# A change to a kernel

A Trainium2 kernel in raw Bass. Each change is traced through the code before it is run; then its result is given, and at the end why.

## The inputs

From the reference program:

~~~python
D_MODEL = 2048
BATCH = 1
SEQ = 256
DEPTH = 2
DEC_BATCH = 8
DEC_SEQ = 8
PAST_LEN = 2048
PAGE_SIZE = 128
N_A = DEPTH // 2
N_B = DEPTH - N_A
CONV_CH = D_MODEL
CONV_W = 3
N_HEADS = 16
N_KV = 4
GRP = N_HEADS // N_KV
HEAD_DIM = D_MODEL // N_HEADS
N_BRANCH = 3
BLK = 64
N_SEL = 16
WINDOW = 512
Q_BLK = 64
ROPE_THETA = 10000.0
EPS = 1e-6
NEG = -1e30
FORCE = 1e3
kernel_name = 'yoco_shortconv_nsa_step'
_drawn_inputs = setup_inputs
def setup_inputs(seed: int = 0) -> dict:
    key = jax.random.key(seed)
    ks = jax.random.split(key, 18)
    n_pages = PAST_LEN // PAGE_SIZE
    n_used = DEC_BATCH * n_pages
    n_pool = n_used + max(1, n_used // 4)
    win_buf = min(WINDOW, PAST_LEN)
    HD = N_HEADS * HEAD_DIM
    def nrm(k, shape, scale=1.0):
        return jax.random.normal(k, shape, jnp.float32) * scale
    return {
        'x_prompt': nrm(ks[0], (BATCH, SEQ, D_MODEL)),
        'x_sample': nrm(ks[1], (DEC_BATCH, DEC_SEQ, D_MODEL)),
        'state_conv': nrm(ks[2], (N_A, DEC_BATCH, CONV_W - 1, CONV_CH)),
        'cache_kv': nrm(ks[3], (n_pool, PAGE_SIZE, 4, N_KV, HEAD_DIM)),
        'state_win': nrm(ks[4], (DEC_BATCH, win_buf, 2, N_KV, HEAD_DIM)),
        'page_table': jax.random.permutation(ks[5], n_pool)[:n_used].reshape(DEC_BATCH, n_pages).astype(jnp.int32),
        'g_a': 1.0 + nrm(ks[6], (N_A, D_MODEL), 0.02),
        'w_in_a': nrm(ks[7], (N_A, D_MODEL, 4 * CONV_CH), D_MODEL ** -0.5),
        'conv_w': nrm(ks[8], (N_A, CONV_W, CONV_CH), CONV_W ** -0.5),
        'w_out_a': nrm(ks[9], (N_A, CONV_CH, D_MODEL), CONV_CH ** -0.5),
        'g_kv': 1.0 + nrm(ks[10], (D_MODEL,), 0.02),
        'w_kv': nrm(ks[11], (D_MODEL, N_BRANCH * 2 * N_KV * HEAD_DIM), D_MODEL ** -0.5),
        'g_k': 1.0 + nrm(ks[12], (N_BRANCH, HEAD_DIM), 0.02),
        'w_cmp': (1.0 + nrm(ks[13], (BLK, 2, N_KV), 0.1)) / BLK,
        'g_b': 1.0 + nrm(ks[14], (N_B, D_MODEL), 0.02),
        'w_qz': nrm(ks[15], (N_B, D_MODEL, 4 * HD + N_BRANCH * N_HEADS), D_MODEL ** -0.5),
        'g_q': 1.0 + nrm(ks[16], (N_B, HEAD_DIM), 0.02),
        'w_out_b': nrm(ks[17], (N_B, HD, D_MODEL), HD ** -0.5),
    }
def setup_inputs(seed=0):
    import zlib
    import numpy as np
    out = dict(_drawn_inputs(seed))
    spreads = {}
    factors = {'cache_kv': 3.613, 'g_kv': 2.858, 'g_k': 4.137, 'w_cmp': 8.0, 'g_b': 8.0, 'g_q': 8.0}
    for name, (base, spread) in spreads.items():
        noise = np.random.default_rng([zlib.crc32(name.encode()), seed]).standard_normal(out[name].shape)
        drawn = base * np.exp(spread * noise) if base else spread * noise
        out[name] = __import__('jax').numpy.asarray(drawn.astype(out[name].dtype))
    for name, factor in factors.items():
        out[name] = (out[name] * factor).astype(out[name].dtype)
    return out
~~~

## The kernel

This version passes the check below. Parts that the changes do not touch are left out, as marked.

~~~python
from contextlib import ExitStack
import numpy as np
import concourse.bass as bass
import concourse.mybir as mybir
F32 = mybir.dt.float32
FR = mybir.dt.float32r
BF16 = mybir.dt.bfloat16
I32 = mybir.dt.int32
ACT = mybir.ActivationFunctionType
ALU = mybir.AluOpType
AX = mybir.AxisListType
P = 128
D = 2048
KT = D // P
NP = 256
B, T = 8, 8
NS = B * T
NT = NP + NS
H, G = 16, 4
HD = 128
PAST, PAGE, BLK, WIN = 2048, 128, 64, 512
N_SEL = 16
NPG = PAST // PAGE
NBK = PAST // BLK
# ... lines 25 to 30 left out
UNIT = 256
GATES = 3 * H
WS = 4
WSZ = KT // 4 * UNIT
GK = 2
# ... lines 36 to 38 left out
HALF = KT // 2 // GK
ZS = 2
CS = 2
CPG = 4
# ... lines 43 to 46 left out
TOK = ((0, P), (P, P), (NP, NS))
class Chain:
    def __init__(self, eng, sem):
        self.eng, self.sem, self.base, self.n = eng, sem, 0, 0
    def __call__(self, ins):
        self.n += 1
        ins.then_inc(self.sem, 1)
        self.eng.wait_ge(self.sem, self.base + self.n)
    def enter(self, i, per):
        self.start, self.per = self.base + self.n, per
        self.base, self.n = i * per + self.start, 0
    def leave(self, trips):
        assert self.n == self.per, (self.n, self.per)
        self.base, self.n = self.start + trips * self.per, 0
# ... lines 61 to 69 left out
KEY_USE = (0, 2, 4, 8, 10)
VWIN_USE, VSEL_USE, V_USES = 6, 12, 20
def build(nc, ins, consts, outs, scratch):
# ... lines 73 to 76 left out
    with ExitStack() as ctx:
        def sem(name):
            return ctx.enter_context(nc.semaphore(name))
        ps = ctx.enter_context(nc.psum_tensor("ps", [P, 8, 512], F32))
# ... lines 81 to 94 left out
        kcT, vcN = sb("kcT", B, P), sb("vcN", B, HD)
        WRING = 7168
        wring = sb("wring", WRING)
        w_hi, w_lo = sb("w_hi", HS, GK, UNIT, dt=FR), sb("w_lo", HS, GK, UNIT, dt=FR)
        hn_hi, hn_lo = sb("hn_hi", KT, NT, dt=FR), sb("hn_lo", KT, NT, dt=FR)
        as_f32 = lambda a: a.bitcast(F32)
        BIG = 30480
        big = sb("big", BIG)
        class Region:
            def __init__(self, lo, hi):
                self.at, self.hi = lo, hi
            def take(self, *shape):
                n = int(np.prod(shape))
                v = big[:, self.at:self.at + n]
                self.at += n
                assert self.at <= self.hi, ("region", self.at, self.hi)
# ... lines 111 to 114 left out
        kc = lambda a: a.rearrange("p (k c) -> p k c", c=UNIT)
# ... lines 116 to 121 left out
        XLO = BIG - KT * NT
        xT = big[:, XLO:BIG].rearrange("p (k t) -> p k t", k=KT)
        rstd = big[:, XLO - NT:XLO]
        keep = Region(0, BIG)
        qS = keep.take(B, H * T)
        qP = keep.take(H, NP)
        kTs = keep.take(2, G, NT)
        vts = keep.take(2, 3, G * HD)
        pcK = keep.take(G, PBK)
        pcV = keep.take(G, HD)
        tmp = Region(keep.at, XLO - NT)
        kro = tmp.take(G, NT)
        vto, kto = tmp.take(3, 3, G * HD), tmp.take(3, 3, G * HD)
        HEADS = tmp.at
        raw, sq, rs, kn, ra = (tmp.take(2, NT) for _ in range(5))
        wgt = wring[:, WS * WSZ:WS * WSZ + KT * GATES].rearrange("p (k c) -> p k c", c=GATES)
        wg_hi, wg_lo = (w[:].rearrange("p h k c -> p (h k c)")[:, 0:KT * GATES].rearrange("p (k c) -> p k c", c=GATES)
                        for w in (w_hi, w_lo))
        hnf_b = [big[:, a:a + 2 * NT].rearrange("p (k t) -> p k t", t=NT) for a in range(HEADS, HEADS + 8 * NT, 2 * NT)]
        gd = kro[:, 0, :]
        early = Region(0, XLO - NT)
        yT = early.take(KT, NT)
        pgs = early.take(CS, CPG, 2 * G * HD)
        pg = [pgs[:, s] for s in range(CS)]
        xin = big[:, KT * NT:KT * NT + 3 * D].rearrange("p (t d) -> p t d", t=3)
        cpad = early.take(2, NP + 2)
        spad = early.take(2, B, T + 2)
        csb = early.take(2, NT)
        ssum = big[:, early.at:early.at + 4 * NT].rearrange("p (q t) -> p q t", q=4)
        ez, bc = (early.take(2, NT) for _ in range(2))
        stT = early.take(KT, 2 * B)
        cso = early.take(KT, 2 + 2 * B)
        kcs = early.take(HD)
        xsq = early.take(KT, NT)
# ... lines 156 to 159 left out
        hnf = [early.take(GK, NT) for _ in range(4)]
        main = Region(keep.at, BIG)
        zS = main.take(3, H, NS)
        oS = main.take(3, B, H * T)
        LATE = main.at
        KTb = main.take(G, 512)
        Pp = KTb.rearrange("p g k -> p (g k)")[:, 0:4 * 384].rearrange("p (a q) -> p a q", a=4)
        S = main.take(WIN + NS + PAST + NS)
# ... lines 168 to 174 left out
        vst = main.take(2, 2, HD)
        pvst = main.take(HD)
        qst = main.take(2, NP)
        qSb = main.take(H * T)
        vcst, kcst = main.take(HD), main.take(P)
        msb = main.take(P)
        pcm, psc, bmask = main.take(P), main.take(NBK), main.take(NBK)
        pcT = main.take(H * T)
        pcTp = main.take(2, NP)
        pcs = main.take(4, PBK)
        stat = main.take(64)
        otmp = main.take(2, NP)
        vslot.append(main.take(2, VSZ // 2))
        late = Region(LATE, XLO)
        oTs = late.take(H, NS)
        oadd = late.take(H, NS)
        xst = [late.take(2, NT) for _ in range(2)]
        ysb = [late.take(3, UNIT) for _ in range(2)]
# ... lines 193 to 199 stand in the diff
        vec_full, vec_out = sem("vec_full"), sem("vec_out")
        sq_out, sum_out, sum_full, var_out, sd_out, hn_out = (sem(n) for n in (
            "sq_out", "sum_out", "sum_full", "var_out", "sd_out", "hn_out"))
        w_full, w_used = [sem(f"w_full{s}") for s in range(WS)], sem("w_used")
        wait_carrier = sem("wait_carrier")
        hi_out, split_out, hn_raw, hn_hid = sem("hi_out"), sem("split_out"), sem("hn_raw"), sem("hn_hid")
        z_full = [sem(f"z_full{s}") for s in range(ZS)]
        v_full, v_used = [sem(f"v_full{s}") for s in range(VS)], sem("v_used")
        pg_full, pg_used = [sem(f"pg_full{s}") for s in range(CS)], sem("pg_used")
        c_out, h_used, e_out, zc_used, b_used, y_out = (sem(n) for n in (
            "c_out", "h_used", "e_out", "zc_used", "b_used", "y_out"))
        kc_out, vc_out = sem("kc_out"), sem("vc_out")
        kct_full, kct_out = sem("kct_full"), sem("kct_out")
        cs_full, cs_out = sem("cs_full"), sem("cs_out")
        x1_out = sem("x1_out")
        dchain, achain = sem("dchain"), sem("achain")
        cs_store, x1_store, kv_store, wcopy = (sem(n) for n in ("cs_store", "x1_store", "kv_store", "wcopy"))
# ... lines 217 to 222 stand in the diff
        st_sample, st_prompt = sem("st_sample"), sem("st_prompt")
        t_full, t_free = sem("t_full"), sem("t_free")
        s_full, s_free, m_full, m_free = sem("s_full"), sem("s_free"), sem("m_full"), sem("m_free")
        ze_out, zu_free = sem("ze_out"), sem("zu_free")
        cexp_in, cexp_out, wexp_in, wexp_out, sexp_in, sexp_out, pexp_in, pexp_out = (sem(n) for n in (
            "cexp_in", "cexp_out", "wexp_in", "wexp_out", "sexp_in", "sexp_out", "pexp_in", "pexp_out"))
        p_ready, rank_out, pp_ready, os_full = sem("p_ready"), sem("rank_out"), sem("pp_ready"), sem("os_full")
        x1_back = sem("x1_back")
        ots_out, x2_out, y_full, y_free = sem("ots_out"), sem("x2_out"), sem("y_full"), sem("y_free")
        y_stored = [sem("y_stored0"), sem("y_stored1")]
        U_MIX, U_KV, U_QUERY, U_OUT = 64, 80, 104, 120
        G_Z = U_OUT * HALF
        ZG = 3 * KT // GK
        G_OUT = G_Z + B * ZG
        HDALL = H * HD
        def wload(sp, w, half, col, use, n):
            col = sp.snap(col)
            for q in range(2):
                s, row = (2 * n + q) % WS, (2 * half + q) * D // 4
                sp.wait_ge(split_out, use * HALF + GPS * (q + 1))
                sp.sem_inc(wait_carrier, 1)
                sp.dma_start(slot[s], w[row:row + D // 4, bass.ds(col, UNIT)]
                             .rearrange("(k p) c -> p k c", p=P)).then_inc(w_full[s], 16)
        def empty_t(eng, copy, n, i):
            kind, c, g = T_USES[n]
            bank = 4 + n % 2
# ... lines 249 to 251 left out
            four = ps[:, bank, :].rearrange("p (a q) -> p a q", a=4)
            if kind == "keys":
                ins = copy(KTb[:, g, :], ps[:, bank, :])
            elif kind in ("probs_win", "probs_sel"):
                ins = copy(PT[c % 2], four)
            elif kind == "probs_new":
                ins = copy(PTn[0:NS, 0, :], ps[0:NS, bank, 0:P])
            elif kind == "prompt":
                ins = copy(Pp[:, :, c * P:(c + 1) * P], four)
            else:
                ins = copy(pcTp[0:PBK], ps[0:PBK, bank, :].rearrange("p (t q) -> p t q", t=2))
            ins.then_inc(t_free, 1)
        NORM_A, MIXED, NORM_KV, NORM_B, GATED = range(1, 6)
        RAWS = (NORM_A, NORM_KV, NORM_B)
        PIECES = KT // GK
        piece = lambda q: slice(GK * q, GK * q + GK)
        def normed(buf):
            return lambda q: [((slice(None), piece(q)), buf[q % len(buf)])]
        def mixed(q):
            return [((slice(None), piece(q)), yT[:, piece(q)])]
        def gated(q):
            return [((slice(None), piece(q), slice(0, NP)), qP[:, piece(q)]),
# ... lines 274 to 278 left out
        def _(sp):
            sp.dma_start(ident[:], consts["ident"]).then_inc(x_in[0], 16)
            for half in range(2):
                cols = slice(half * D // 2, (half + 1) * D // 2)
                for tt, (t0, n) in enumerate(TOK[:2]):
                    sp.dma_start(xin[:, tt, cols], x_prompt[0, t0:t0 + n, cols]).then_inc(x_in[half], 16)
                sp.dma_start(xin[0:NS, 2, cols], x_sample.rearrange("b t d -> (b t) d")[:, cols]).then_inc(x_in[half], 16)
# ... lines 286 to 303 left out
            def conv_step(i, first):
                for n in range(8):
                    quarter, half = (1, 2, 3, 0)[n // 2], n % 2
                    if not (first and n < 2):
                        wload(sp, w_in_a[0], half, i * UNIT + quarter * D, i * 8 + n, n)
                    if first and n == 0:
                        sp.wait_ge(tp_full, KT)
# ... lines 311 to 324 left out
            def window_copy(b):
                sp.dma_start(win_s[bass.ds(b, 1), 0:WIN - T].rearrange("o l c g d -> o (l c g d)"),
                             state_win[bass.ds(b, 1), T:WIN].rearrange("o l c g d -> o (l c g d)")).then_inc(wcopy, 16)
            sp.dma_start(wgt, w_qz[0, :, 4 * HDALL:4 * HDALL + GATES].rearrange("(k p) c -> p k c", p=P)).then_inc(wg_in, 16)
# ... lines 329 to 337 left out
            def zload(i, use):
                u, kk, s = use // 8, use % 8, use % ZS
                col = sp.snap(i * UNIT + (1 + u) * HDALL)
                sp.wait_ge(split_out, i * ZG + (G_Z + WS * GPS - ZS + use + 1))
                sp.dma_start(zslot[s], w_qz[0, kk * GK * P:(kk + 1) * GK * P, bass.ds(col, UNIT)]
                             .rearrange("(k p) c -> p k c", p=P)).then_inc(z_full[s], 16)
            def vload(i, use, first, window, chunk, part, which):
# ... lines 345 to 353 left out
                for k in range(2):
                    j = 4 * chunk + 2 * part + k
                    if window:
                        src = state_win[bass.ds(i, 1), j * P:(j + 1) * P, which].rearrange("o l g d -> (o l) (g d)")
                    else:
                        page = sp.value_load(ptab[0:1, bass.ds(i * NPG + j, 1)], min_val=0, max_val=cache_kv.shape[0] - 1)
                        src = cache_kv[bass.ds(page, 1), :, 2 + which].rearrange("o l g d -> (o l) (g d)")
                    srcs.append(src)
                sp.wait_ge(v_used, i * V_USES + use + 1)
# ... lines 363 to 392 left out
            with sp.Fori(1, B) as i:
                main_step(i, False)
            def out_load(i, n, first):
                if first and n == 2:
                    sp.wait_ge(ots_out, 4)
                    sp.dma_start(xT, x1_dram.rearrange("p (k t) -> p k t", k=KT)).then_inc(x1_back, 16)
                for q in range(2):
                    s, row, col = (2 * n + q) % WS, (2 * (n % 2) + q) * D // 4, i * 4 * UNIT + n // 2 * UNIT
# ... lines 401 to 404 left out
                    elif not first or n > 1:
                        sp.wait_ge(split_out, G_OUT + (i * 8 + n) * HALF + GPS * (q + 1))
                    sp.dma_start(slot[s], w_out_b[0, row:row + D // 4, col:col + UNIT]
# ... lines 408 to 412 left out
            sp.wait_ge(cs_store, 32)
            sp.wait_ge(x1_store, 16)
            sp.wait_ge(kv_store, 16 * 12)
            for q in y_stored:
                sp.wait_ge(q, 32 * 4)
        @block.gpsimd
        def _(pool):
            pool.sem_inc(split_out, WS * GPS)
            pool.sem_inc(w_used, HS)
            pool.sem_inc(pg_used, CS)
            pool.sem_inc(x1_out, 2)
# ... lines 424 to 429 stand in the diff
            pool.sem_inc(m_free, 1)
            for count in (zc_used, b_used, kc_out, vc_out, kct_out, zu_free, m_full, kcp_out, kt_full, h_used, y_out, rope_out):
                pool.sem_inc(count, 1)
            nc.gpsimd.memset(w8[:], 0.0).then_inc(w2_zero, 1)
            def rest_of(g, raw, h):
                pool.wait_ge(hi_out, g + 1)
                nc.gpsimd.tensor_tensor(w_lo[:, h], raw, as_f32(w_hi[:, h]), ALU.subtract).then_inc(split_out, 1)
            def split(g, raw, h):
                pool.wait_ge(w_used, g + 1)
                pool.sem_inc(wait_carrier, 1)
                nc.gpsimd.tensor_scalar(w_hi[:, h], raw, 1.0, 0.0, ALU.mult, ALU.add).then_inc(hi_out, 1)
                rest_of(g, raw, h)
            def rests(lo, hi):
                with pool.Fori(lo * HALF // (WS * GPS), hi * HALF // (WS * GPS)) as j:
                    for g in range(WS * GPS):
                        rest_of(j * (WS * GPS) + g, slot[g // GPS][:, g % GPS * GK:(g % GPS + 1) * GK, :], g % HS)
            rests(0, U_QUERY)
            pool.wait_ge(wg_out, 1)
            nc.gpsimd.tensor_tensor(wg_lo, wgt, as_f32(wg_hi), ALU.subtract).then_inc(wg_out, 1)
            rests(U_QUERY, U_OUT)
# ... lines 450 to 452 left out
            def stage_sample(i):
                nc.gpsimd.tensor_copy(vcst, vcN[:, bass.ds(i, 1)].rearrange("p o d -> p (o d)")).then_inc(st_sample, 1)
                nc.gpsimd.tensor_copy(kcst, kcT[:, bass.ds(i, 1)].rearrange("p o n -> p (o n)")).then_inc(st_sample, 1)
                nc.gpsimd.tensor_copy(qSb, qS[:, bass.ds(i, 1), :].rearrange("p o c -> p (o c)")).then_inc(st_sample, 1)
            def step(i, more):
                pool.wait_ge(m_full, i * NMU + 1)
                nc.gpsimd.tensor_copy(qst, qP[:, bass.ds(i * 2, 2), :]).then_inc(st_prompt, 1)
                for br in range(2):
                    nc.gpsimd.tensor_copy(vst[:, br], vts[:, br, 0:2, bass.ds(i // 2 * HD, HD)]).then_inc(st_prompt, 1)
                nc.gpsimd.tensor_copy(pvst[0:PBK, :], pcV[0:PBK, bass.ds(i // 2, 1), :].rearrange("p o d -> p (o d)")).then_inc(st_prompt, 1)
# ... lines 463 to 487 left out
        def _(pe):
            def mm(out, lhsT, rhs, start=True, stop=True, **kw):
                return nc.tensor.matmul(out, lhsT, rhs, start=start, stop=stop, **kw)
            def tr(out, in_):
                n = in_.shape[0]
                return nc.tensor.transpose(out, in_, ident[0:n, 0:n])
            for kt in range(KT):
                if kt % 8 == 0:
                    pe.wait_ge(x_in[kt // 8], 64)
                if kt >= 8:
                    pe.wait_ge((tpd_free, tpa_free)[kt % 2], (kt - 8) // 2 + 1)
# ... lines 499 to 504 left out
            tr(ps[:, 0, 0:100], vecs[0:100, :]).then_inc(vec_full, 1)
# ... lines 506 to 514 left out
            def products(out, w, x, start, stop):
                (wh, wl), (xh, xl) = w, x
                mm(out, wh, xh, start=start, stop=False, skip_group_check=True)
                mm(out, wh, xl, start=False, stop=False, skip_group_check=True)
                return mm(out, wl, xh, start=False, stop=stop, skip_group_check=True)
            def granule(g, k, c):
                return w_hi[:, g % HS, k, c], w_lo[:, g % HS, k, c]
            def split_wait(g):
                pe.wait_ge(split_out, g + (WS * GPS + 1))
            def half_unit(g0, bank, half, filled=0, aside=None):
                for g in range(HALF):
                    split_wait(g0 + g)
                    if filled:
                        pe.wait_ge(hn_out, PIECES * (filled - 1) + HALF * half + g + 1)
                    for t in range(2):
                        for k in range(GK):
                            kt = half * 8 + g * GK + k
                            last = products(ps[:, bank + t, 0:NT], granule(g, k, slice(t * P, (t + 1) * P)),
                                            (hn_hi[:, kt, :], hn_lo[:, kt, :]), kt == 0, kt == KT - 1)
                    last.then_inc(w_used, 1)
                    if g == 1 and aside:
                        aside()
            with pe.Fori(0, B) as i:
                for n in range(8):
                    u, half = n // 2, n % 2
                    if half == 0:
# ... lines 541 to 548 left out
                    half_unit(i * 32 + n * HALF, 2 * (u % 2), half, NORM_A if u == 0 else 0)
                    if half == 0:
# ... lines 551 to 556 left out
                        for k in range(CPG):
                            at = NBK - 2 - (PAGE // BLK) * (q * CPG + k)
                            for c in range(2):
                                for g in range(G):
                                    last = mm(ps[32 * g:32 * g + 32, 6 + c, 0:HD], w8[:, c, g, at:at + NBK],
                                              pg[q % CS][:, k, (c * G + g) * HD:(c * G + g + 1) * HD],
                                              start=q == 0 and k == 0, stop=q == GROUPS - 1 and k == CPG - 1, skip_group_check=True)
                        last.then_inc(pg_used, 1)
                    if n == 7:
                        pe.wait_ge(kc_out, i + 1 + 1)
                        pe.wait_ge(kct_out, i + 1)
                        tr(ps[:, 5, 0:P], kcs).then_inc(kct_full, 1)
            with pe.Fori(0, 2) as i:
                for n in range(8):
                    u, half = n // 2, n % 2
                    if half == 0:
                        pe.wait_ge(x1_out, i * 4 + u + 1)
                    half_unit(i * 32 + (U_MIX + n) * HALF, 2 * (u % 2), half, MIXED if u == 0 else 0)
            sum_partitions(2, 4)
            pe.wait_ge(y_out, B + 1)
            pe.wait_ge(kct_out, B + 1)
            for n in range(4):
                if n == 3:
                    pe.wait_ge(x1_out, 2 + 8)
                for k in range(4):
                    last = tr(ps[0:18, CS_BANKS[n], k * P:(k + 1) * P], cso[:, 4 * n + k, :])
                last.then_inc(cs_full, 1)
            def head_sums(q):
# ... lines 585 to 622 stand in the diff
                if kt % GK == 0:
                    pe.wait_ge(hn_out, PIECES * (NORM_B - 1) + kt // GK + 1)
                last = products(ps[0:GATES, 5, 0:NT], (wg_hi[:, kt, :], wg_lo[:, kt, :]), (hn_hi[:, kt, :], hn_lo[:, kt, :]),
                                kt == 0, kt == KT - 1)
# ... lines 627 to 633 stand in the diff
                        last = mm(ps[:, 6 + c, g * PBK + 2 * tt:g * PBK + 2 * tt + 2], src[:, 0, tt, g * HD:(g + 1) * HD], w2[:, c, g, :])
            last.then_inc(pc_full, 1)
            pe.wait_ge(ge_out, 1)
            with pe.Fori(0, 2) as i:
                for n in range(8):
                    u, half = n // 2, n % 2
                    if half == 0:
                        pe.wait_ge(sqr_out, i * 4 + 6 + u + 1)
                    half_unit(i * 32 + (U_QUERY + n) * HALF, 2 * (u % 2), half, NORM_B if u == 0 else 0,
                              (lambda: head_sums(i * 4 + 6 + u - 1)) if half == 0 and u >= 1 else None)
                head_sums(i * 4 + 6 + 3)
            pe.wait_ge(pc_out, 2)
            for g in range(G):
                last = tr(ps[0:PBK, 6, g * HD:(g + 1) * HD], pcvT[:, g, :])
            last.then_inc(pv_full, 1)
            pe.wait_ge(hv_out, 14)
            with pe.Fori(0, B) as i:
# ... lines 651 to 661 left out
                def z_part(part):
# ... lines 663 to 665 left out
                    split_wait(i * ZG + (G_Z + part))
                    for t in range(2):
                        for k in range(GK):
                            kt = kk * GK + k
                            last = products(ps[:, 2 * (u % 2) + t, 0:NT], granule(part, k, slice(t * P, (t + 1) * P)),
                                            (hn_hi[:, kt, :], hn_lo[:, kt, :]), kt == 0, kt == KT - 1)
                    last.then_inc(w_used, 1)
                def keys(c, g):
                    for h in range(2):
                        use = KEY_USE[c] + h
                        if g == 0:
                            pe.wait_ge(v_full[use % VS], i * (32 * V_USES // VS) + 32 * (use // VS + 1))
                    bank = t_bank()
                    for p in range(4):
                        last = tr(ps[:, bank, p * P:(p + 1) * P], vslot[(KEY_USE[c] + p // 2) % VS][:, p % 2, g * HD:(g + 1) * HD])
# ... lines 681 to 691 left out
                def pv(use, probs, start, last_chunk=False):
                    for p in range(4):
# ... lines 694 to 696 left out
                        if p % 2 == 0:
                            pe.wait_ge(v_full[s], i * (32 * V_USES // VS) + 32 * ((use + p // 2) // VS + 1))
# ... lines 699 to 715 left out
                for g in range(G):
# ... lines 717 to 733 left out
                    if g == 2:
                        m_bank(3)
                        tr(ps[:, 7, 0:P], pcm).then_inc(m_full, 1)
# ... lines 737 to 746 left out
                bank = t_bank()
# ... lines 748 to 750 left out
                tr(ps[0:NS, 7, 0:P], S[:, WN:WN + NS]).then_inc(m_full, 1)
# ... lines 752 to 771 left out
                for c in range(5):
                    if c < 4:
                        pe.wait_ge(sexp_out, i * 5 + (c + 1 if c < 3 else 5))
                    bank = t_bank(c == 4)
# ... lines 776 to 790 left out
                for c, (kt, qt) in enumerate(((0, 0), (0, 1), (1, 1))):
                    pe.wait_ge(pp_ready, i * 3 + qt + 1)
                    bank = t_bank()
# ... lines 794 to 797 left out
                bank = t_bank()
# ... lines 799 to 844 left out
        def _(dve):
            v = nc.vector
            link = Chain(dve, dchain)
            v.memset(cpad[:, :, 0:2], 0.0)
            for kt in range(0, KT, 2):
                dve.wait_ge(tp_full, kt + 1)
                v.tensor_copy(xT[:, kt, :], ps[:, kt % 8, 0:NT]).then_inc(tpd_free, 1)
# ... lines 852 to 854 left out
            v.tensor_copy(stT.rearrange("p k c -> p (k c)"), ps[:, 1, 0:2 * B * KT]).then_inc(vec_out, 1)
# ... lines 856 to 872 left out
            def sum_squares(n, q):
                dve.wait_ge(sq_out, 4 * (n - 1) + q + 1)
                v.tensor_reduce(ssum[:, bass.ds(q, 1), :].rearrange("p o t -> p (o t)"),
                                xsq[:, bass.ds(q * 4, 4), :].rearrange("p k t -> p t k"), AX.X, ALU.add).then_inc(sum_out, 1)
            def norm(n, bank, gcol, filling):
                dve.wait_ge(sum_full, n)
                v.tensor_scalar(rstd, ps[:, bank, 0:NT], 1.0 / D, EPS, ALU.mult, ALU.add).then_inc(var_out, 1)
# ... lines 880 to 895 left out
            with dve.Fori(0, B) as i:
                link.enter(i, 6)
                done = lambda u: dve.wait_ge(w_used, (i * 8 + (1 + 2 * u + 2)) * HALF)
# ... lines 899 to 911 left out
                for w in range(3):
                    for t in range(2):
                        tap = vecT[:, bass.ds(i * 2 + (48 + w * KT + t), 1)]
# ... lines 915 to 920 left out
                    link(ins)
                done(2)
                dve.wait_ge(e_out, i + 1)
                link(v.tensor_scalar(ez, ez, 1.0, None, ALU.add))
                link(v.reciprocal(ez, ez))
# ... lines 926 to 928 left out
                v.tensor_copy(kcs, ps[:, 6, 0:HD]).then_inc(kc_out, 1)
# ... lines 930 to 934 left out
                v.tensor_tensor(yT[:, bass.ds(i * 2, 2), :], bc, ez, ALU.mult).then_inc(y_out, 1)
                dve.wait_ge(kct_full, i + 1)
                v.tensor_copy(kcT[:, bass.ds(i, 1)].rearrange("p o n -> p (o n)"), ps[:, 5, 0:P]).then_inc(kct_out, 1)
            link.leave(B)
            for q in range(PIECES):
                rest(q, MIXED, mixed)
            with dve.Fori(0, 2) as i:
                for u in range(4):
                    dve.wait_ge(w_used, (i * 8 + (1 + U_MIX + 2 * u + 2)) * HALF)
                    x = xT[:, bass.ds(i * 8 + 2 * u, 2), :]
# ... lines 945 to 947 left out
            norm(2, 4, KT, NORM_KV)
            def head_norm(q, gain, outs_, before):
                dve.wait_ge(hs_full, q + 1)
                v.tensor_scalar(rs, ps[:, 4:6, 0:NT], 1.0 / HD, EPS, ALU.mult, ALU.add).then_inc(hv_out, 1)
                dve.wait_ge(hsd_out, q + 1)
                link(v.reciprocal(rs, rs))
                v.scalar_tensor_tensor(out=kn, in0=raw, scalar=gain, in1=rs, op0=ALU.mult, op1=ALU.mult).then_inc(kn_out, 1)
                dve.wait_ge(kn_out, q + 1)
                two = lambda a: a.unsqueeze(1).to_broadcast([a.shape[0], 2, NT])
                v.tensor_tensor(ra, kn, two(cosT[:]), ALU.mult)
                v.tensor_tensor(rs[0:64], kn[64:128], two(sinT[64:128]), ALU.mult)
                link(v.tensor_tensor(rs[64:128], kn[0:64], two(sinT[0:64]), ALU.mult))
                before()
                for o, sel in outs_[:-1]:
                    v.tensor_tensor(o, sel(ra), sel(rs), ALU.add)
# ... lines 963 to 983 stand in the diff
            dve.wait_ge(ge_out, 1)
            v.tensor_scalar(gd[0:GATES], gd[0:GATES], 1.0, None, ALU.add).then_inc(gd_out, 1)
            with dve.Fori(0, 2) as i:
                link.enter(i, 8)
                for u in range(4):
                    h = i * 8 + 2 * u
                    outs_ = [(qP[:, bass.ds(h, 2), :], lambda a: a[:, :, 0:NP])]
                    for t in range(2):
                        outs_.append((qS[:, :, bass.ds((h + t) * T, T)],
                                      lambda a, t=t: a[:, t, NP:NT].rearrange("p (b s) -> p b s", b=B)))
                    head_norm(i * 4 + 6 + u, vecT[:, 99:100], outs_, lambda: None)
            link.leave(2)
# ... lines 996 to 1002 left out
            with dve.Fori(0, B) as i:
                link.enter(i, PER_MAIN)
# ... lines 1005 to 1009 left out
                def negmax(a, src):
                    link(v.tensor_reduce(st(a), src, AX.X, ALU.max, negate=True))
                    return v.tensor_scalar(st(a), st(a), SCALE, None, ALU.mult)
                def normalise(a, probs):
                    link(v.reciprocal(st(a + 2), st(a + 1)))
                    return v.tensor_scalar(probs, probs, st(a + 2), None, ALU.mult)
                def output(n, br, total):
                    link(v.reciprocal(total, total))
                    dve.wait_ge(m_full, i * NMU + n + 1)
                    v.tensor_scalar(oS[:, br, bass.ds(i, 1), :].rearrange("p o c -> p (o c)"), ps[:, 7, 0:HD], total, None, ALU.mult).then_inc(m_free, 1)
                def z_unit(u):
# ... lines 1021 to 1024 left out
                    link(v.reciprocal(ezm, ezm))
                    bank = 2 * (u % 2)
                    v.tensor_tensor(zgP[:, u], ezm[:, :, 0:NP], ps[:, bank:bank + 2, 0:NP], ALU.mult)
                    v.tensor_tensor(zS[:, u, bass.ds(i * 2, 2), :], ezm[:, :, NP:NT], ps[:, bank:bank + 2, NP:NT], ALU.mult).then_inc(zu_free, 1)
# ... lines 1029 to 1077 left out
                def prompt_scores(qt, t):
                    s_wait(CHUNKS + 2 * qt + t)
                    bank = ps[:, 6, :].rearrange("p (a k) -> p a k", a=2)
# ... lines 1081 to 1147 left out
            for u in range(8):
                dve.wait_ge(w_used, HS + G_OUT + 2 * HALF * (u + 1))
# ... lines 1150 to 1153 left out
        def _(act):
            s = nc.scalar
            link = Chain(act, achain)
            for kt in range(1, KT, 2):
                act.wait_ge(tp_full, kt + 1)
                s.copy(xT[:, kt, :], ps[:, kt % 8, 0:NT]).then_inc(tpa_free, 1)
            def lead_w(i, before, lo, hi):
                for g in range(lo, hi):
                    if g % GPS == 0:
                        act.wait_ge(w_full[g // GPS % WS], i * (16 * 32 // (WS * GPS)) + 16 * ((before + g) // (WS * GPS) + 1))
                    act.wait_ge(w_used, i * 32 + (before + g + 1))
                    s.copy(w_hi[:, g % HS], slot[g // GPS % WS][:, g % GPS * GK:(g % GPS + 1) * GK, :]).then_inc(hi_out, 1)
            def lead(n, src, ready=None, beside=lambda q: None):
                for q in range(PIECES):
                    if ready:
                        act.wait_ge(*ready(q))
                    for d, x in src(q):
                        ins = s.copy(hn_hi[d], x)
# ... lines 1172 to 1175 left out
            def square(q):
                s.activation(xsq[:, bass.ds(q * 4, 4), :], xT[:, bass.ds(q * 4, 4), :], ACT.Square).then_inc(sq_out, 1)
# ... lines 1178 to 1184 left out
            lead_w(0, 0, 0, HS)
            norm(1)
            lead(NORM_A, normed(hnf), raws(NORM_A))
            with act.Fori(0, B) as i:
                lead_w(i, 0, HS, 12)
                act.wait_ge(w_used, (i * 8 + (1 + 2)) * HALF)
                act.wait_ge(w2_done, 2)
                act.wait_ge(h_used, i + 1)
                s.copy(csb, ps[:, 0:2, 0:NT]).then_inc(c_out, 1)
                lead_w(i, 0, 12, 28)
                act.wait_ge(w_used, (i * 8 + (1 + 6)) * HALF)
                act.wait_ge(y_out, i + 1)
                s.activation(ez, ps[:, 0:2, 0:NT], ACT.Exp, scale=-1.0).then_inc(e_out, 1)
                lead_w(i, 0, 28, 32 + HS)
                act.wait_ge(pg_used, i * GROUPS + (CS + GROUPS))
                s.copy(vcN[:, bass.ds(i, 1)].rearrange("p o d -> p (o d)"), ps[:, 7, 0:HD]).then_inc(vc_out, 1)
            act.wait_ge(w_used, HS + U_MIX * HALF)
            lead(MIXED, mixed, lambda q: (y_out, q + 2))
            with act.Fori(0, 2) as i:
                at = U_MIX * HALF
                lead_w(i, at, HS, 20)
                act.wait_ge(x1_out, i * 4 + 4)
                square(i * 2)
                lead_w(i, at, 20, 32 + HS)
                act.wait_ge(x1_out, i * 4 + 6)
                square(i * 2 + 1)
            norm(2)
            at = U_KV * HALF
            lead(NORM_KV, normed(hnf), raws(NORM_KV), lambda q: lead_w(0, at, q + 2, q + 3) if q >= 2 else None)
            for n in range(4):
                act.wait_ge(cs_full, n + 1)
                s.copy(crow[0:18, n * 512:(n + 1) * 512], ps[0:18, CS_BANKS[n], :]).then_inc(cs_out, 1)
            act.wait_ge(cs_out, 4)
# ... lines 1218 to 1228 stand in the diff
                act.wait_ge(hv_out, q + 1)
# ... lines 1230 to 1246 stand in the diff
                s.copy(kTs[:, bass.ds(i // 2, 1)].rearrange("p o g t -> p (o g) t"), kro).then_inc(kcp_out, 1)
            act.wait_ge(wg_in, 16)
            act.wait_ge(w_used, HS + U_QUERY * HALF)
            s.copy(wg_hi, wgt).then_inc(wg_out, 1)
            lead(NORM_B, normed(hnf_b), raws(NORM_B))
            act.wait_ge(g_full, 1)
# ... lines 1253 to 1259 stand in the diff
                for c, src in ((0, kto), (1, vto)):
                    if br < 2:
                        dp = rows_p[0, :, 2 * br + c].rearrange("(t p) g d -> p t (g d)", p=P)
                        ds_ = rows_s[:, :, 2 * br + c].rearrange("b t g d -> (b t) (g d)")
                        act.dma_start(dp, src[:, br, 0:2, :]).then_inc(kv_store, 16)
                        act.dma_start(ds_, src[0:NS, br, 2, :]).then_inc(kv_store, 16)
                    else:
                        dp = win_p[0, :, c].rearrange("(t p) g d -> p t (g d)", p=P)
                        act.dma_start(dp, src[:, br, 0:2, :]).then_inc(kv_store, 16)
                        act.dma_start(win_s[:, WIN - T:WIN, c].rearrange("b t g d -> b t (g d)"), src[0:NS, br, 2, :]).then_inc(kv_store, 16)
            for i in range(2):
                at, last = U_QUERY * HALF, i == 1
                lead_w(i, at, HS, 12)
                if i == 0:
# ... lines 1274 to 1280 stand in the diff
            act.wait_ge(kv_store, 16 * 12)
            act.wait_ge(rope_out, 15)
            act.wait_ge(gates_out, 16)
            act.wait_ge(x1_store, 16)
            act.wait_ge(vts_out, 2)
            with act.Fori(0, B) as i:
                st = lambda a, n=1: stat[:, a:a + n]
                def empty(lo, hi):
                    for n in range(lo, hi):
                        if T_USES[n][0] == "probs_win":
                            act.wait_ge(rank_out, i + 1)
                        empty_t(act, s.copy, n, i)
                def exp_z(u):
                    act.wait_ge(w_used, i * ZG + (HS + G_Z + 8 * u + 8))
                    act.wait_ge(zu_free, i * 3 + u + 1)
                    s.activation(ezm, ps[:, 2 * (u % 2):2 * (u % 2) + 2, 0:NT], ACT.Exp, scale=-1.0).then_inc(ze_out, 1)
                def exp_prompt(qt, lo=0, hi=4):
                    act.wait_ge(pexp_in, i * 3 + qt + 1)
                    for a in range(lo, hi):
                        x = Sp[:, qt, a, 0:(qt + 1) * P]
                        ins = s.activation(x, x, ACT.Exp, bias=st(16 + 4 * qt + a), scale=SCALE, accum_out=st(24 + 4 * qt + a))
# ... lines 1302 to 1305 left out
                s.activation(pcm, msb, ACT.Exp, bias=st(0), scale=SCALE, accum_out=st(1)).then_inc(cexp_out, 1)
                empty(1, 5)
                act.wait_ge(wexp_in, i + 1)
                s.activation(S[:, 0:WIN + NS], S[:, 0:WIN + NS], ACT.Exp, bias=st(3), scale=SCALE, accum_out=st(4)).then_inc(wexp_out, 1)
# ... lines 1310 to 1315 left out
                for c in range(5):
                    x = S[:, SL + c * 512:min(SL + (c + 1) * 512, SN + NS)]
                    s.activation(x, x, ACT.Exp, bias=st(6), scale=SCALE, accum_out=st(SSUM + c)).then_inc(sexp_out, 1)
# ... lines 1319 to 1327 left out
                s.activation(pcs, pcs, ACT.Exp, scale=SCALE).then_inc(pexp_out, 1)
                empty(25, NTU)
            act.wait_ge(m_free, B * NMU + 1)
            act.wait_ge(w_used, HS + G_OUT)
            def lead_out(lo, hi):
                for g in range(lo, hi):
                    if g % GPS == 0:
                        act.wait_ge(w_full[g // GPS % WS], 16 * ((G_Z + g) // (WS * GPS) + 1))
                    act.wait_ge(w_used, G_OUT + g + 1)
                    s.copy(w_hi[:, g % HS], slot[g // GPS % WS][:, g % GPS * GK:(g % GPS + 1) * GK, :]).then_inc(hi_out, 1)
            lead(GATED, gated, lambda q: (ots_out, q // 2 + 1), lambda q: lead_out(q, q + 1) if q < HS else None)
            done = HS
            for n in range(8):
# ... lines 1341 to 1347 left out
                s.copy(ysb[n % 2][0:NS, 2, :], ps[0:NS, Y_BANK + 2 * (n % 2) + 1, 0:UNIT]).then_inc(y_free, 1)
# ... lines 1349 to 1356 left out
def tables():
    f = np.float32
    half = HD // 2
# ... lines 1360 to 1402 left out
~~~

## The check

Each version is built for the chip and then run in the instruction-level simulator with its race detector on. The run must end, and the outputs must be finite and agree with the reference within bounds. A version can fail by a data race, a semaphore race, a deadlock, NaN or inf, wrong values, a read of memory that it has not written, or a refusal by the build. The simulator fills memory that was never written with NaN and refuses most reads of bytes that still belong to an earlier tile.

## Change 1, to the kernel above

~~~diff
--- before.py
+++ after.py
@@ -193,7 +193,7 @@
         WN, SL, SN = WIN, WIN + NS, WIN + NS + PAST
         CS_BANKS = (5, 6, 7, 3)
         Y_BANK = 4
-        KT_BANKS, VT_BANKS = (2, 3, 1), (6, 7, 0)
+        KT_BANKS = VT_BANKS = (6, 7, 5)
         x_in, misc_in, consts_in = [sem("x_in0"), sem("x_in1")], sem("misc_in"), sem("consts_in")
         w2_zero, w2_done, consts_used = sem("w2_zero"), sem("w2_done"), sem("consts_used")
         tp_full, tpd_free, tpa_free = sem("tp_full"), sem("tpd_free"), sem("tpa_free")
@@ -217,6 +217,7 @@
         sqr_out, hs_full, hv_out, hsd_out, kn_out, rope_out, kcp_out = (sem(n) for n in (
             "sqr_out", "hs_full", "hv_out", "hsd_out", "kn_out", "rope_out", "kcp_out"))
         kt_full, kt_out, vt_out = sem("kt_full"), sem("kt_out"), sem("vt_out")
+        vr_out, vt_full = sem("vr_out"), sem("vt_full")
         pc_full, pc_out, pv_full, pv_out, vts_out = (sem(n) for n in ("pc_full", "pc_out", "pv_full", "pv_out", "vts_out"))
         wg_in, wg_out, g_full, ge_out, gd_out, gates_out = (sem(n) for n in ("wg_in", "wg_out", "g_full", "ge_out", "gd_out", "gates_out"))
         gb_full, gb_used = sem("gb_full"), sem("gb_used")
@@ -424,6 +425,7 @@
             pool.sem_inc(sqr_out, 2)
             pool.sem_inc(kt_out, 3)
             pool.sem_inc(vt_out, 3)
+            pool.sem_inc(vr_out, 2)
             pool.sem_inc(v_used, VS)
             pool.sem_inc(t_free, 2)
             pool.sem_inc(s_free, 1)
@@ -585,38 +587,43 @@
                 pe.wait_ge(sqr_out, 2 + q + 1)
                 mm(ps[:, 4, 0:NT], ones[:], sq[:, 0, :])
                 mm(ps[:, 5, 0:NT], ones[:], sq[:, 1, :]).then_inc(hs_full, 1)
-            with pe.Fori(0, 3) as i:
+            def turn_v(m, src, hf):
+                pe.wait_ge(vr_out, m + 2 + 1)
+                pe.wait_ge(vt_out, 3 * m + 3)
+                for tt, (t0, nt) in enumerate(TOK):
+                    for j in range(2):
+                        last = tr(ps[0:nt, VT_BANKS[tt], hf * UNIT + j * HD:hf * UNIT + (j + 1) * HD], src[:, j, t0:t0 + nt])
+                    last.then_inc(vt_full, 1)
+            for i in range(3):
                 for n in range(8):
-                    half = n % 2
-                    if n < 4:
-                        if n == 0:
-                            pe.wait_ge(vt_out, i * 3 + 1)
-                            pe.wait_ge(kt_out, i * 3 + 3)
-                        if n == 2:
-                            pe.wait_ge(cs_out, 4)
-                        half_unit(i * 32 + (U_KV + n) * HALF, 2 * (n // 2), half, NORM_KV if n < 2 else 0)
-                    else:
-                        if n == 4:
-                            pe.wait_ge(sqr_out, i * 2 + 3)
-                            pe.wait_ge(vt_out, i * 3 + 3)
-                        hf = (n - 4) // 2
-                        for g in range(HALF):
-                            split_wait(i * 32 + ((U_KV + n) * HALF + g))
-                            for tt, (t0, nt) in enumerate(TOK):
-                                for k in range(GK):
-                                    kt = half * 8 + g * GK + k
-                                    last = products(ps[0:nt, VT_BANKS[tt], hf * UNIT:(hf + 1) * UNIT],
-                                                    (hn_hi[:, kt, t0:t0 + nt], hn_lo[:, kt, t0:t0 + nt]),
-                                                    granule(g, k, slice(0, UNIT)), kt == 0, kt == KT - 1)
-                            last.then_inc(w_used, 1)
+                    u, half = n // 2, n % 2
+                    if n == 0:
+                        pe.wait_ge(vr_out, i * 2 + 1)
+                    if n == 2:
+                        pe.wait_ge(vr_out, i * 2 + 2)
+                        pe.wait_ge(cs_out, 4)
+                    if n == 4:
+                        pe.wait_ge(sqr_out, i * 2 + 3)
+                    if n == 6:
+                        pe.wait_ge(sqr_out, i * 2 + 4)
+                    half_unit(i * 32 + (U_KV + n) * HALF, 2 * (u % 2), half, NORM_KV if n < 2 else 0)
+                    if n == 1 and i:
+                        turn_v(i * 2 - 1, sq, 1)
+                    if n == 2:
+                        pe.wait_ge(vt_out, i * 6 + 3)
                     if n in (2, 4):
                         head_sums(i * 2 + n // 4)
                     if n == 6:
                         pe.wait_ge(rope_out, i * 2 + 2 + 1)
+                        pe.wait_ge(hv_out, i * 2 + 2)
                         for tt, (t0, nt) in enumerate(TOK):
                             for g in range(G):
                                 last = tr(ps[0:nt, KT_BANKS[tt], g * HD:(g + 1) * HD], kro[:, g, t0:t0 + nt])
                             last.then_inc(kt_full, 1)
+                    if n == 7:
+                        pe.wait_ge(kt_out, i * 3 + 3 + 3)
+                        turn_v(i * 2, raw, 0)
+            turn_v(5, sq, 1)
             pe.wait_ge(hv_out, 6)
             pe.wait_ge(wg_out, 2)
             for kt in range(KT):
@@ -627,7 +634,7 @@
             last.then_inc(g_full, 1)
             pe.wait_ge(w2_done, 2)
             pe.wait_ge(kt_out, 3 + 9)
-            pe.wait_ge(vt_out, 12)
+            pe.wait_ge(vt_out, 3 + 18)
             for c, src in ((0, kto), (1, vto)):
                 for tt in range(2):
                     for g in range(G):
@@ -963,21 +970,23 @@
                 o, sel = outs_[-1]
                 v.tensor_tensor(o, sel(ra), sel(rs), ALU.add).then_inc(rope_out, 1)
                 dve.wait_ge(rope_out, 1 + q + 1)
-            with dve.Fori(0, 3) as i:
-                link.enter(i, 4)
+            def v_rows(i, hf):
+                for tt, (t0, nt) in enumerate(TOK):
+                    dve.wait_ge(vt_full, 3 * (2 * i + hf) + tt + 1)
+                    v.tensor_copy(vto[0:nt, i, tt, hf * UNIT:(hf + 1) * UNIT], ps[0:nt, VT_BANKS[tt], hf * UNIT:(hf + 1) * UNIT]).then_inc(vt_out, 1)
+            for i in range(3):
+                if i:
+                    v_rows(i - 1, 1)
                 for gp in range(2):
                     def before(gp=gp):
                         if gp == 0:
                             dve.wait_ge(kcp_out, i + 1)
                             dve.wait_ge(kt_full, i * 3 + 1)
                     head_norm(i * 2 + gp, vecT[:, bass.ds(i + 96, 1)], [(kro[:, 2 * gp:2 * gp + 2, :], lambda a: a)], before)
-                dve.wait_ge(w_used, (i * 8 + (1 + U_KV + 8)) * HALF)
-                for tt in (2, 0, 1):
-                    nt = TOK[tt][1]
-                    v.tensor_copy(vto[0:nt, bass.ds(i, 1), tt, :].rearrange("p o c -> p (o c)"), ps[0:nt, VT_BANKS[tt], :]).then_inc(vt_out, 1)
-            link.leave(3)
+                v_rows(i, 0)
             dve.wait_ge(rope_out, 7)
             scale_rows(NORM_B, 2 * KT, hnf_b)
+            v_rows(2, 1)
             dve.wait_ge(pc_full, 1)
             v.tensor_copy(pcK.rearrange("p g n -> p (g n)"), ps[:, 6, 0:G * PBK]).then_inc(pc_out, 1)
             v.tensor_copy(pcvT[:].rearrange("p g n -> p (g n)"), ps[:, 7, 0:G * PBK]).then_inc(pc_out, 1)
@@ -1218,11 +1227,13 @@
             act.dma_start(conv_p.rearrange("l b w d -> (l b w) d"), crow[0:2, :]).then_inc(cs_store, 16)
             act.dma_start(conv_s.rearrange("l b w d -> (l b w) d"), crow[2:18, :]).then_inc(cs_store, 16)
             act.dma_start(x1_dram.rearrange("p (k t) -> p k t", k=KT), xT).then_inc(x1_store, 16)
-            def squares(q, use, bank):
+            def squares(q, use, bank, turned=0):
                 act.wait_ge(w_used, use * HALF)
                 if not isinstance(q, int) or q:
                     act.wait_ge(kn_out, q)
                     act.wait_ge(hs_full, q)
+                    if turned:
+                        act.wait_ge(vt_full, turned)
                 s.copy(raw, ps[:, bank:bank + 2, 0:NT])
                 s.activation(sq, ps[:, bank:bank + 2, 0:NT], ACT.Square).then_inc(sqr_out, 1)
             def root(q):
@@ -1230,17 +1241,24 @@
                 s.activation(rs, rs, ACT.Sqrt).then_inc(hsd_out, 1)
             for i in range(3):
                 lead_w(i, at, HS if i else PIECES + 2, 12)
-                squares(i * 2, i * 8 + (1 + U_KV + 2), 0)
+                squares(i * 2, i * 8 + (1 + U_KV + 2), 0, 6 * i)
                 lead_w(i, at, 12, 16)
                 root(i * 2)
                 lead_w(i, at, 16, 22)
                 squares(i * 2 + 1, i * 8 + (1 + U_KV + 4), 2)
                 lead_w(i, at, 22, 24)
                 root(i * 2 + 1)
-                lead_w(i, at, 24, 32)
+                lead_w(i, at, 24, 28)
+                act.wait_ge(w_used, (i * 8 + (1 + U_KV + 6)) * HALF)
+                act.wait_ge(kn_out, i * 2 + 2)
+                s.copy(raw, ps[:, 0:2, 0:NT]).then_inc(vr_out, 1)
+                lead_w(i, at, 28, 32)
                 for tt, (t0, nt) in enumerate(TOK):
                     act.wait_ge(kt_full, i * 3 + tt + 1 + 1)
                     s.copy(kto[0:nt, bass.ds(i, 1), tt, :].rearrange("p o c -> p (o c)"), ps[0:nt, KT_BANKS[tt], :]).then_inc(kt_out, 1)
+                act.wait_ge(w_used, (i * 8 + (1 + U_KV + 8)) * HALF)
+                act.wait_ge(hs_full, i * 2 + 2)
+                s.copy(sq, ps[:, 2:4, 0:NT]).then_inc(vr_out, 1)
                 if i < 2:
                     lead_w(i, at, 32, 32 + HS)
                 act.wait_ge(cs_store, 32)
@@ -1253,7 +1271,7 @@
             lead_w(0, U_QUERY * HALF, 0, HS)
             s.activation(gd[0:GATES], ps[0:GATES, 5, 0:NT], ACT.Exp, scale=-1.0).then_inc(ge_out, 1)
             act.wait_ge(kt_out, 3 + 9)
-            act.wait_ge(vt_out, 12)
+            act.wait_ge(vt_out, 3 + 18)
             s.copy(vts[:, :, 0:2, :], vto[:, 1:3, 0:2, :]).then_inc(vts_out, 1)
             s.copy(vts[0:NS, :, 2, :], vto[0:NS, 1:3, 2, :]).then_inc(vts_out, 1)
             for br in range(3):
@@ -1274,7 +1292,7 @@
                     act.wait_ge(gd_out, 1)
                     act.dma_start(gates_dram, gd[0:GATES]).then_inc(gates_out, 16)
                 for u in range(4):
-                    squares(i * 4 + 6 + u, i * 8 + (1 + U_QUERY + 2 * u + 2), 2 * (u % 2))
+                    squares(i * 4 + 6 + u, i * 8 + (1 + U_QUERY + 2 * u + 2), 2 * (u % 2), 18)
                     lead_w(i, at, 8 * u + 12, min(8 * u + 15, 32 if last else 32 + HS))
                     root(i * 4 + 6 + u)
                     lead_w(i, at, 8 * u + 15, min(8 * u + 20, 32 if last else 32 + HS))
~~~

### Trace

1. The diff, in order.
 - Banks: `KT_BANKS = VT_BANKS = (6, 7, 5)`; before, K had (2, 3, 1) and V had (6, 7, 0).
 - Semaphores `vr_out` and `vt_full` are new; Pool pre-increments `vr_out` by 2.
 - PE: the loop is unrolled. V is computed channel-major in banks 0-3 by `half_unit`. `turn_v` transposes `raw` or `sq` into banks 6, 7, 5, and one `turn_v(5, sq, 1)` follows the loop. The later `vt_out` wait becomes 3 + 18.
 - DVE: `v_rows` copies half rows into `vto`. `v_rows(2, 1)` stands after `scale_rows(NORM_B, ...)`.
 - ACT: `squares` gains `turned`. V products are copied to `raw` and `sq` with `vr_out`. The final `vt_out` wait is 21.

2. Are the totals right? `vt_out` has 3 pre-increments plus 6 calls of 3, so 21. `vr_out` has 2 + 6 = 8, and `turn_v(5)` wants 5 + 3 = 8. `vt_full` reaches 18, the `turned` value in the query loop. `kt_out` is 3 + 9 = 12. All the waits are reachable in count.

3. Shapes and values: `half_unit` leaves output channel t*128+p on partition p of bank pair entry t. `tr(ps[0:nt, bank, hf*256+j*128 ...], src[:, j, t0:t0+nt])` turns [128, nt] into [nt, 128] against a 128-wide identity, in fp32. Columns hf*256..+256 hold V unit hf, as the old `hf*UNIT` slice did. The values are as before. `link` without `enter` in a Python loop only counts on, and a later `enter` takes `base + n`, so the chain holds.

4. Trip i=0. n=0 needs `vr_out` 1 and n=2 needs 2, both from the pre-increments, and `cs_out` 4 clears banks 5, 6, 7, 3. n=4 needs `sqr_out` 3, meaning squares(0) has read banks 0 and 1. n=6 needs 4, meaning squares(1) has read banks 2 and 3. After n=6, `rope_out` 3 and `hv_out` 2 guard `kro` and bank 5 before the K transposes. After n=7, `kt_out` 6 shows that ACT emptied all three K banks, and `vr_out` 3 shows `raw` filled. This trip closes.

5. Could ACT overwrite `raw` or `sq` too early? The copy to `raw` waits for `kn_out` 2i+2, so head_norm(2i+1) has read `raw`. The copy to `sq` waits for `hs_full` 2i+2, so the ones matmuls have read `sq`. At i=1, `squares(2, ..., 6)` waits for `vt_full` 6, so turn_v(0) and turn_v(1) are finished.

6. Trip i=1, looking for a deadlock. DVE first runs `v_rows(0, 1)`, needing `vt_full` 4..6 from turn_v(1). PE issues that after n=1, needing `vr_out` 4 and `vt_out` 6. ACT gave `vr_out` 4 before leading the next weights, and v_rows(0, 0) gave `vt_out` 6. PE then does n=2, waits for `vt_out` 9 and runs head_sums(2) into banks 4 and 5, so bank 5 is free of V data. ACT's leads up to g=11 need 8 granules used, which n=0 and n=1 supply. There is no cycle. i=2 runs alike, with `vt_out` 15 at n=2.

7. Now the tail. After trip 2, PE has issued turn_v(4, raw) and goes to `turn_v(5, sq, 1)`, which needs `vr_out` 8 and `vt_out` 18. The third increment of `v_rows(2, 0)` supplies 18. DVE then does `dve.wait_ge(rope_out, 7)`, already met, and runs `scale_rows(NORM_B, 2 * KT, hnf_b)`. Where is `hnf_b`? Its buffers begin at `range(HEADS, HEADS + 8 * NT, 2 * NT)`, and `raw, sq, rs, kn, ra` are taken from HEADS in pieces of 2*NT. So hnf_b[0] is `raw` and hnf_b[1] is `sq`, byte for byte.

8. Is the DVE write to hnf_b[0] safe? `v_rows(2, 0)` waited for `vt_full` 15, so turn_v(4) has finished with `raw`. That one is ordered.

9. Is the DVE write to hnf_b[1] ordered after PE's six reads of `sq` in turn_v(5)? `vt_full` 16..18 marks those reads done, and DVE waits for it in `v_rows(2, 1)`, placed after `scale_rows`. The body of `scale_rows` is left out. It cannot depend on later PE work: PE's next steps, the gate products, need `hn_out` for NORM_B, which comes downstream of scale_rows. `vt_full` did not exist in the passing code, and the diff adds no such wait there. DVE releases PE with `vt_out` 18 and then begins overwriting the same region. Nothing orders the pair. This is a data race in SBUF, and part of the last V half of branch 2 could be replaced by normed x.

10. Bank 5 in the same tail. turn_v(5) puts token tile 2 in `ps[0:64, 5, 256:512]`. PE continues with `pe.wait_ge(hv_out, 6)`, `pe.wait_ge(wg_out, 2)` and `hn_out`, then writes `ps[0:GATES, 5, 0:NT]`, that is partitions 0..47, columns 0..319. Columns 256..319 overlap V rows that DVE reads in `v_rows(2, 1)`. The wait `vt_out` 3 + 18 comes only after the gate products. Could `hn_out` imply the read? No: DVE's next step after v_rows(2, 1) waits for `pc_full`, which PE gives after the gates, so the normed pieces must be complete without v_rows(2, 1). The write and the read are unordered. Even disjoint columns would not help, because the PSUM page of the Trainium skill says two engines on one bank and quadrant at once collide whichever columns they touch.

11. Remaining places. PE's pc products write banks 6 and 7 only after `vt_out` 21 and `kt_out` 12, so the last V reads there are closed. ACT's reads of `vto` also wait for 21. In the query loop, `squares` waits for `vt_full` 18 before rewriting `raw` and `sq`, but that comes after the trouble in steps 9 and 10. Two more semaphores are unlikely to exceed the 256 on the core, of which some are reserved; the full count is not printed.

12. Weighing: the loop itself holds for all three trips, and counts and shapes are sound. The fault is the deferred last V half. First met is the DVE write of hnf_b[1] against PE's read of `sq`. Then comes the gate matmul into bank 5 against the DVE read. Neither has an ordering wait on any schedule, so the race detector should report before wrong values are compared. The only doubt is the unprinted body of `scale_rows`, and the bank 5 fault does not rest on it. The forecast is a data race.

Verdict before the run: it fails with a data race (chance of passing: 4 in 100).

### Result

The version failed with a data race.

~~~text
RaceCondition: Single-core race (core 0)
WRITE(big) without proper synchronization with prior op WRITE(big) which is Activation instruction #524, but this WRITE is only synchronized with Activation instructions through #523.
Prior Instruction I-10867 : ACT TensorCopy wait:S[hs_full]>=6 out=[dt.float32@big_set+22416:[[30480, 128], [1, 640]]] in=[dt.float32@ps_set+1024:[[4096, 128], [512, 2], [1, 320]]]  update:S[vr_out]++1
Current Instruction I-9357 : DVE TensorScalarPtr out=[dt.float32@big_set+22416:[[30480, 128], [1, 320]]] in=[dt.float32@big_set+26000:[[30480, 128], [1, 320]], dt.float32@vecT_set+34:[[100, 128], [1, 1]], dt.float32@big_set+25040:[[30480, 128], [1, 320]]] op0=AluOpType.mult reverse0=False op1=AluOpType.mult reverse1=False apply_transpose=False is_tensor_scalar_addr=False is_scalar_tensor_tensor=True is_tensor_tensor_scan=False negate_second_output=False 
~~~

## Trying a fix

Step 9 found it: `big_set+22416` is `hnf_b[1]`, which is `sq`. The message names the third `sq` copy (`hs_full` 6) instead of `turn_v(5, sq, 1)`'s reads. `v_rows(2, 1)` before `scale_rows` orders both, and likely also closes step 10's bank 5.

~~~diff
--- before.py
+++ after.py
@@ -986,6 +986,6 @@
                 v_rows(i, 0)
             dve.wait_ge(rope_out, 7)
+            v_rows(2, 1)
             scale_rows(NORM_B, 2 * KT, hnf_b)
-            v_rows(2, 1)
             dve.wait_ge(pc_full, 1)
             v.tensor_copy(pcK.rearrange("p g n -> p (g n)"), ps[:, 6, 0:G * PBK]).then_inc(pc_out, 1)
~~~

`vt_full` 16 to 18 now reach DVE before it writes `hnf_b`; PE gave them after `vr_out` 8, so ACT's copy is covered too. `turn_v(5, sq, 1)` needs only `vr_out` 8 and `vt_out` 18, neither of which waits for `scale_rows`, so no cycle appears. The gate products wait for `hn_out`, likely downstream of the moved reads. Counts stay unchanged. The left-out bodies and a fault hidden later remain the risk. Chance of passing: 88 in 100.

The patched version passed the check.

The run confirms that the moved call clears the reported overlap with no deadlock or wrong value; the patched version was not run on a chip. It cures the fault: DVE waits for the last V turn before it reuses `sq`. Bank 5 was never reported; which waits close it rests on left-out lines, as "likely" admits. `scale_rows` loses its overlap with `turn_v(5, sq, 1)`. A `vt_full` 18 wait before `scale_rows` would also protect `sq`.

## Why change 1 failed

The Trainium skill's overview says that engines run in parallel and synchronize only through semaphores, and that rule decides the case: handing PE a count gives DVE no right to the bytes that PE and ACT still use. Before the change, `sq` held nothing but squares and was dead once the ones matmuls had read it, so DVE's progress through the head norms was protection enough. A chip could likewise lose V data (not run).

The trace in hindsight. Steps 7 and 9 decided it: two names share bytes, and no wait before `scale_rows` covers the last V half. Step 12 is false in "First met is the DVE write of `hnf_b[1]` against PE's read of `sq`": the message pairs it with ACT's copy, which is unordered too; step 9 looked only at PE's reads. Step 10's bank 5 fault was not reported, so the runs do not confirm it; in the patched version DVE's reads of that bank come before `scale_rows`, and so, where the left-out lines give `hn_out` downstream of it, before the pieces that the gates wait for. Step 9 rested partly on the unprinted body of `scale_rows`; the message settles that it has no wait covering ACT's copy ahead of the reported write.

To carry over. When a change keeps a scratch buffer live longer, list every other name for the same bytes, and for the next writer find a wait, or a chain of waits through other engines, that covers both the new fill and its last reader. Do the same for a PSUM bank whose evacuation is deferred.
